# A change to a kernel

A Trainium2 kernel in Tile. Each change is traced through the code before it is run; then its result is given, and at the end why.

## The inputs

From the reference program:

~~~python
D_MODEL = 1024
BATCH = 1
SEQ = 512
DEPTH = 1
HEAD_DIM = 64
ROPE_THETA = 10000.0
RMS_EPS = 1e-6
NEG_INF = -1e30
Q_BLOCK = 64
A_HEADS = 8
IDX_HEADS = 8
IDX_DIM = 32
DSA_TOPK_MAX = 256
B_HEADS = 8
B_KV_HEADS = 2
B_GROUP = B_HEADS // B_KV_HEADS
CMP_LEN = 32
CMP_STRIDE = 16
CMP_HIDDEN = 128
SLC_LEN = 64
SLC_TOPN = 16
WINDOW = 512
N_GROUPS = 4
EXPERTS_PER_GROUP = 8
N_EXPERTS = N_GROUPS * EXPERTS_PER_GROUP
TOP_K_INNER = 2
D_EXPERT = 256
MOE_BLOCK = 256
IN_SPLITS = (A_HEADS * HEAD_DIM, HEAD_DIM, HEAD_DIM, IDX_HEADS * IDX_DIM, IDX_DIM, IDX_HEADS,
             B_HEADS * HEAD_DIM, 6 * B_KV_HEADS * HEAD_DIM, 3 * B_HEADS, D_MODEL, D_MODEL)
IN_WIDTH = sum(IN_SPLITS)
SPLIT_POINTS = tuple(int(v) for v in np.cumsum(IN_SPLITS)[:-1])
DEPTH_2 = 2
MIX_WIDTH = D_MODEL
ATT_WIDTH = MIX_WIDTH // 2
FOURIER_WIDTH = MIX_WIDTH - ATT_WIDTH
N_HEADS = 8
HEAD_DIM_2 = ATT_WIDTH // (2 * N_HEADS)
V_HEAD_DIM = 2 * HEAD_DIM_2
N_FGROUPS = 4
Q_BLOCK_2 = 128
def setup_inputs(seed=0):
    out = dict(first_inputs(seed))
    for name, value in second_inputs(seed + 1).items():
        if name != "x":
            out[name + "_2"] = value
    return out
def setup_inputs(seed=0):
    import zlib
    import numpy as np
    out = dict(_drawn_inputs(seed))
    spreads = {}
    factors = {'pe_k': 8.0,
     'b_group': 8.0,
     'b_expert': 8.0,
     'norm_final': 2.699,
     'ln_in_g_2': 5.126,
     'ln_in_b_2': 3.022,
     'subln_g_2': 38.45,
     'b_f_2': 34.529,
     'ln1_g_2': 3.953,
     'ln1_b_2': 3.587,
     'ln2_g_2': 3.871,
     'ln2_b_2': 10.131}
    for name, (base, spread) in spreads.items():
        noise = np.random.default_rng([zlib.crc32(name.encode()), seed]).standard_normal(out[name].shape)
        drawn = base * np.exp(spread * noise) if base else spread * noise
        out[name] = jnp.asarray(drawn.astype(out[name].dtype))
    for name, factor in factors.items():
        out[name] = (out[name] * factor).astype(out[name].dtype)
    return out
~~~

## The kernel

This version passes the check below. Parts that the changes do not touch are left out, as marked.

~~~python
import math
from contextlib import ExitStack
import numpy as np
import concourse.bass as bass
import concourse.tile as tile
from concourse import mybir
import concourse._compat as _compat
def _warn_once_fixed(msg, *args, **kwargs):
    kwargs.pop("level", None)
_compat.warn_once_per_call_stack = _warn_once_fixed
_compat.log.warn_once_per_call_stack = _warn_once_fixed
try:
    bass.log.warn_once_per_call_stack = _warn_once_fixed
# ... lines 14 to 17 left out
I32 = mybir.dt.int32
AF = mybir.ActivationFunctionType
OP = mybir.AluOpType
AX = mybir.AxisListType
PSUM = bass.MemoryType.PSUM
DRAM = bass.MemoryType.DRAM
T = 512
D = 1024
NT = 4
KT = 8
D_FF = 2816
NH2 = 8
ALPHA = 4.0 ** 0.25
NEG = -1e30
# ... lines 32 to 37 stand in the diff
    c["c_ident"] = np.eye(128, dtype=np.float32)
    c["c_ones2"] = (i[:, None] // 64 == i[None, :] // 64).astype(np.float32)
    a = 2.0 * np.pi * ((i[:, None] * i[None, :]) % 128) / 128.0
    c["c_chan"] = (np.stack([np.cos(a), np.sin(a)], 1) / 256.0).astype(np.float32)
    t, s = np.arange(T), np.arange(258)
    a = 2.0 * np.pi * ((t[:, None] * s[None, :]) % T) / T
    c["c_seq"] = np.stack([np.cos(a), np.sin(a)], 0).astype(np.float32)
    slope = 2.0 ** -(np.arange(NH2) + 1.0)
# ... lines 46 to 72 left out
    c["c_causal"] = np.stack([up, up.T], 1).astype(np.float32) * np.float32(NEG)
    n = np.arange(32)
    q = np.arange(T).reshape(NT, 128)
    hid = (16 * n[None, None, :] + 31 > q[:, :, None]) | (n == 31)
    c["c_cmpq"] = (hid.transpose(1, 0, 2) * np.float32(NEG)).astype(np.float32)
    c["c_cmpk"] = (hid.transpose(2, 0, 1) * np.float32(-1e35)).astype(np.float32)
# ... lines 79 to 89 stand in the diff
        nc = self.nc
        self.cst = ctx.enter_context(tc.tile_pool(name="cst", bufs=1))
        self.w = ctx.enter_context(tc.tile_pool(name="w", bufs=1))
        self.pp = ctx.enter_context(tc.tile_pool(name="pp", bufs=8, space=PSUM))
        self.dr = ctx.enter_context(tc.tile_pool(name="dr", bufs=2, space=DRAM))
        self.hd = self.dr.tile([T, D], F32, name="hd", bufs=1)
        self.ident = self.cst.tile([128, 128], F32, name="ident")
        nc.sync.dma_start(self.ident, I["c_ident"])
# ... lines 98 to 101 left out
        self.mhalf = self.cst.tile([128, 1], F32, name="mhalf")
        nc.vector.memset(self.mhalf, -0.5)
    def bank(self, name="b"):
        return self.pp.tile([128, 512], F32, tag="b", name=name)
    def mm(self, out, a, b, start, stop):
        self.nc.tensor.matmul(out, a, b, start=start, stop=stop)
        self.pe += b.free_size() * (0.425e-3 if b.dtype == F32R else 1.7e-3)
        while self.queue and self.queue[0][0] <= self.pe:
            self.queue.pop(0)[1]()
        for e in [e for e in self.dq if e[0] <= self.pe]:
            self.now(e)
# ... lines 113 to 117 left out
        for _ in gen:
            pass
    def weave(self, chain, fill, ratio):
        live, owed = True, 0.0
        def step():
            nonlocal live, owed
            try:
                rest = next(fill)
# ... lines 126 to 130 left out
        for need in chain:
# ... lines 132 to 135 left out
            elif need is not None:
# ... lines 137 to 139 left out
                if key not in self.done:
                    self.drain()
# ... lines 142 to 151 left out
    def later(self, lag, f, t):
        self.queue.append((self.pe + lag, f, t))
    def flush(self, tiles=NT):
        while self.queue and self.queue[0][2] < tiles:
            self.queue.pop(0)[1]()
    def after(self, lag, f):
        self.dq.append((self.pe + lag, f))
        return self.dq[-1]
# ... lines 160 to 163 left out
    def drain(self):
        while self.dq:
            self.now(self.dq[0])
# ... lines 167 to 174 left out
        nc.scalar.activation(e, out, AF.Exp, scale=-1.0)
        nc.vector.tensor_mul(e, e, v)
        nc.vector.scalar_tensor_tensor(out, e, -1.0, out, op0=OP.add, op1=OP.add)
    def split(self, hi, lo, src, hi_eng=None, lo_eng=None):
        nc = self.nc
        e = hi_eng or nc.scalar
        if e is nc.scalar:
            nc.scalar.activation(hi, src, AF.Copy)
        else:
            e.tensor_copy(hi, src)
        (lo_eng or nc.vector).tensor_sub(lo, src, hi.bitcast(F32))
    def pool(self, name, bufs=1, side="right"):
        cm = self.tc.tile_pool(name=name, bufs=bufs, side=side, reuse_waits="tile")
        p = cm.__enter__()
        return p, lambda: cm.__exit__(None, None, None)
    def wtile(self, src, kn, cols):
        raw, hi, lo = (self.wbuf(n, [128, kn, cols]) for n in "rhl")
        self.nc.sync.dma_start(raw, src)
        self.turns += self.share
        eng = None
        if self.turns >= 1.0:
            self.turns -= 1.0
            eng = self.nc.gpsimd
        self.split(hi, lo, raw, hi_eng=eng and (self.nc.vector, None)[TUNE["hv"]], lo_eng=eng)
        return hi, lo
    WB = {"r": 2, "h": 4, "l": 4}
# ... lines 201 to 220 left out
        kt = w2d.shape[0] // 128
        def f(c):
            return (*self.wtile(w2d[:, c:c + 128].rearrange("(k p) n -> p k n", p=128), kt, 128), c)
        yield from self.gemm_tiles([lambda c=c: f(c) for c in cols], xh, xl, sink, halves)
# ... lines 225 to 234 left out
    def gemmM(self, w2d, xh, xl, korder, sink, head=None):
        late = TUNE["lgm"]
        kt = len(korder)
        for c in range(2):
# ... lines 239 to 257 left out
            rest = []
# ... lines 259 to 266 left out
    def row_bcast(self, pool, src, n, name):
        t = pool.tile([128, n], F32, tag=name, name=name, bufs=1)
        self.nc.sync.dma_start(t, src.rearrange("(o n) -> o n", o=1).to_broadcast([128, n]))
        return t
    def rstd(self, pool, var, scale, eps):
        nc = self.nc
        v = pool.tile([128, 1], F32, tag="rs_v", name="rs_v")
        nc.vector.tensor_scalar(v, var, scale, eps, op0=OP.mult, op1=OP.add)
# ... lines 275 to 285 stand in the diff
        nc = self.nc
        for f in range(0, KT, 4):
            ps = self.bank("tp")
            for j in range(4):
                nc.tensor.transpose(ps[:, j * 128:(j + 1) * 128], x[:, (f + j) * 128:(f + j + 1) * 128], self.ident)
            p = ps.rearrange("p (j t) -> p j t", j=4)
            s = (slice(None), slice(f, f + 4), slice(t * 128, (t + 1) * 128))
            nc.scalar.activation(hh[s], p, AF.Copy)
            nc.vector.tensor_sub(hl[s], p, hh[s].bitcast(F32))
    def rms_norm(self, pool, out, x, g):
        nc = self.nc
        j = pool.tile([128, D], F32, tag="rn_j", name="rn_j")
        ss = pool.tile([128, 1], F32, tag="rn_s", name="rn_s")
        nc.scalar.activation(j, x, AF.Square, accum_out=ss)
        rs = self.rstd(pool, ss, 1.0 / D, 1e-6)
        nc.vector.scalar_tensor_tensor(out, x, rs, g, op0=OP.mult, op1=OP.mult)
    def first_norm(self):
        nc, I = self.nc, self.I
        hT = self.new_hT()
        p, close = self.pool("a", 2)
# ... lines 306 to 313 left out
    def rope_tables(self, rt):
        nc, I = self.nc, self.I
# ... lines 316 to 319 left out
        pf = rt.tile([128, T], F32, tag="t2", name="pf")
# ... lines 321 to 323 left out
            c, s = (rt.tile([128, T], F32, name=f"{x}{n}") for x in "cs")
# ... lines 325 to 341 left out
    def mixer1(self, hT):
        nc, I = self.nc, self.I
        hh, hl, hclose = hT
# ... lines 345 to 350 left out
        VS = pers.tile([128, NT, 5, 128], F32R, name="VS")
# ... lines 352 to 369 left out
        rt, rclose = self.pool("rt")
        ix, iclose = self.pool("ix")
# ... lines 372 to 379 left out
        def put(x, n, f, row, rows, ts, scale=None, src0=0, eng=nc.vector):
# ... lines 381 to 397 left out
        def rope(n, x1, x2, tab, r1, r2, row, ts, scale=None):
            m = ts.stop - ts.start
            C, S = tab
# ... lines 401 to 466 left out
        kt, k2 = k_tiles()
# ... lines 468 to 470 left out
        self.drain()
# ... lines 472 to 634 left out
        def queries(n):
            yield from self.gemm_tiles(pair_tiles(W_IN[n], 64, (n, 0)) + pair_tiles(W_IN[n] + 256, 64, (n, 1)),
                                       hh, hl, sink)
            self.drain()
# ... lines 639 to 648 left out
    def attend1(self, hT, DR, B, top_k):
        nc, I = self.nc, self.I
        hh, hl, hclose = hT
# ... lines 652 to 654 left out
        bias = [ap.tile([128, 8, 66], F32R, name=f"b2{n}") for n in range(3)]
# ... lines 656 to 686 left out
                s = ap.tile([128, 8, 32], F32, tag="cs", name="cs")
# ... lines 688 to 773 left out
                    pl = ap.tile([128, T], F32R, tag="pl", name="pl", bufs=TUNE["eb"])
# ... lines 775 to 792 left out
        def gates():
            def sink(n, ps, ts):
                st = ap.tile([128, T], F32, tag="gst", name="gst", bufs=2)
# ... lines 796 to 798 left out
        def units():
# ... lines 800 to 809 left out
        def chain():
            for n, need in enumerate(units()):
                yield need
                if n % TUNE["ev"] == 0:
                    yield next(top_k, None)
        self.weave(chain(), gates(), TUNE["at"])
        hclose()
        aclose()
    def merge(self, DR):
# ... lines 819 to 824 stand in the diff
        o = {}
        for n in ("ob", "oa"):
            lo = op.tile([128, 4, T], F32R, name=n + "l")
            hi = op.tile([128, 4, T], F32R, name=n + "h")
            for k in range(0, 4, 2):
                a = slice(k, k + 2)
                raw = self.wbuf("r", [128, 2, T])
                nc.sync.dma_start(raw, DR[n].rearrange("(k p) t -> p k t", p=128)[:, a])
# ... lines 833 to 835 left out
        for c in range(0, KT, 4):
            acc = {}
            for n, wn in (("ob", "w_br_b"), ("oa", "w_br_a")):
                for q in range(c, c + 4, 2):
                    wt = self.wtile(I[wn][0][:, q * 128:(q + 2) * 128].rearrange("(k p) n -> p k n", p=128), 4, 256)
                    for j in (q, q + 1):
# ... lines 842 to 845 left out
                        g = sg.tile([128, T], F32, tag="g" + n, name="g", bufs=5 if n == "ob" else 2)
                        nc.sync.dma_start(g, DR["g"][j + (8 if n == "ob" else 0)])
                        nc.scalar.activation(g, g, AF.Sigmoid)
                        nc.vector.tensor_mul(g, ps, g)
                        if n == "ob":
                            acc[j] = g
                        else:
                            nc.gpsimd.tensor_add(g, g, acc[j])
# ... lines 854 to 898 stand in the diff
        e = slice(e, e + 1) if isinstance(e, int) else bass.ds(e, 1)
# ... lines 900 to 936 stand in the diff
        wr = rp.tile([128, KT, 2, 36], F32R, name="wr")
        bias = tl(36)
        for src, b, a, n in (("w_group", "b_group", 0, 4), ("w_expert", "b_expert", 4, 32)):
            nc.gpsimd.dma_start(raw[:, :, a:a + n], I[src][0].rearrange("(k p) n -> p k n", p=128))
            nc.gpsimd.dma_start(bias[:, a:a + n], I[b].to_broadcast([128, n]))
        self.split(wr[:, :, 0], wr[:, :, 1], raw)
        k = mp.tile([128, 312], F32, name="c_moe")
        nc.gpsimd.dma_start(k, I["c_moe"])
        self.iota = mp.tile([128, 256], F32, name="iota")
        nc.gpsimd.dma_start(self.iota, I["c_iota"])
        tri = rp.tile([128, 2, 128], F32R, name="tri")
# ... lines 948 to 1054 stand in the diff
            S = wp.tile([128, NT, ns], F32R, tag="S", name="S")
            for t in range(NT):
                nc.vector.tensor_scalar(S[:, t], self.iota[:, :ns], pos[:, 0, t:t + 1], None, op0=OP.is_equal)
# ... lines 1058 to 1075 stand in the diff
                for t in range(NT):
                    self.mm(ps[:m, q * 6:q * 6 + 6], S[:, t, q * m:(q + 1) * m], V[:, t], t == 0, t == NT - 1)
            s = wp.tile([128, np_, 6], F32, tag="si", name="si")[:m]
            w = wp.tile([128, 6, np_], F32, tag="sw", name="sw", bufs=3)[:m]
            idx = wp.tile([128, np_], I32, tag="ix", name="ix", bufs=3)[:m]
            nc.vector.tensor_copy(s, ps[:m, :6 * np_].rearrange("p (q n) -> p q n", n=6))
            nc.vector.tensor_tensor(w[:, 1], s[:, :, 5], eh, op=OP.is_equal)
            nc.vector.tensor_scalar(w[:, 2], w[:, 1], -1.0, 1.0, op0=OP.mult, op1=OP.add)
            nc.vector.tensor_add(w[:, 3:5].rearrange("p a q -> p q a"), s[:, :, 1:5:2], s[:, :, 2:5:2])
# ... lines 1085 to 1091 stand in the diff
        def fold(out, ps, odd):
            r, s = (slice(64, 128), slice(0, 64)) if odd else (slice(0, 64), slice(64, 128))
            t = wp.tile([128, 512], F32, tag="t", name="t", bufs=3)
            nc.scalar.activation(t[r], ps[s], AF.Copy)
# ... lines 1096 to 1103 stand in the diff
                    self.mm(ps, a, lo[:, i], False, u == 3 and i == 1)
            fold(gu, ps, odd)
        def mid(gu, w, m):
            s = wp.tile([128, 256], F32, tag="s", name="s")[:m]
            nc.scalar.activation(s, gu[:m, :256], AF.Silu)
            nc.vector.scalar_tensor_tensor(s, gu[:m, 256:], w, s, op0=OP.mult, op1=OP.mult)
            return s
        def turn(s, m):
            ps = self.bank()
            for k in range(2):
                nc.tensor.transpose(ps[:, k * m:(k + 1) * m], s[:, k * 128:(k + 1) * 128], self.ident[:m, :m])
            A = wp.tile([128, 2, m // 64, 2, 64], F32R, tag="A", name="A")
            p = ps[:, :2 * m].rearrange("p (k e s) -> p k e s", k=2, s=64)
            for k in range(2):
                nc.scalar.activation(A[:, k, :, 0], p[:, k], AF.Copy)
                nc.vector.tensor_sub(A[:, k, :, 1], p[:, k], A[:, k, :, 0].bitcast(F32))
            return A
        def down(A, e, Y, odd, unit):
            for c in range(2):
                hi, lo = unit("d", c)
                ps = self.bank()
                for k in range(2):
                    a = A[:, k, e].rearrange("p x s -> p (x s)")
                    self.mm(ps, a, hi[:, k], k == 0, False)
# ... lines 1128 to 1142 stand in the diff
        got = {}
        self.run(chunk(0))
        prev = None
        for p in range(17):
# ... lines 1147 to 1149 left out
            if p < 16:
                X, w, idx = got[c]
                gu = wp.tile([128, 512], F32, tag="gu", name="gu")
                next(nxt, None)
                up(X, 2 * (p % 2), gu, False, unit)
                next(nxt, None)
                next(nxt, None)
            if prev:
                A = turn(prev[0], 128)
            if p < 16:
                up(X, 2 * (p % 2) + 1, gu, True, unit)
# ... lines 1161 to 1167 stand in the diff
                scatter(Y, prev[1], 128)
            if p % 2 or p == 16:
                self.run(nxt)
            prev = (s, idx[:, p % 2:p % 2 + 1]) if p < 16 else None
        blk = mp.tile([128, 1], F32, name="blk")
        nc.vector.memset(blk, 0.0)
        eid = mp.tile([1, 1], I32, name="eid")
        n = nc.values_load(self.nblk[0:1, 0:1], min_val=0, max_val=16)
        with tc.For_i(0, n, 1):
            le = wp.tile([128, 32], F32, tag="le", name="le")
            eb = wp.tile([128, 1], F32, tag="eb", name="eb")
            nc.vector.tensor_scalar(le, self.cum, blk, None, op0=OP.is_le)
            nc.vector.tensor_reduce(eb, le, axis=AX.X, op=OP.add)
# ... lines 1181 to 1229 stand in the diff
        hh = p.tile([128, KT, T], F32R, name="hTh")
        hl = p.tile([128, KT, T], F32R, name="hTl")
        return hh, hl, close
    def ffn(self, l, hT, last=None):
        nc, I = self.nc, self.I
        hh, hl, hclose = hT
        fp, fclose = self.pool("ffn")
        NP = D_FF // 128
        ah = fp.tile([128, NP, T], F32R, name="ah")
        al = fp.tile([128, NP, T], F32R, name="al")
        sp, sclose = self.pool("ffs", 3)
# ... lines 1241 to 1258 left out
        nh = self.norm_gemm(I["w_down_2"][l], lambda k, a: ah[:, k, a], lambda k, a: al[:, k, a], list(range(NP)),
# ... lines 1260 to 1262 left out
    def norm_gemm(self, w, xh, xl, korder, g, b, last=None, head=None):
        nc, tc = self.nc, self.tc
        nh = self.new_hT() if last is None else None
        sp, close = self.pool("ng", 2)
        rp, rclose = self.pool("r", side="left")
        r = rp.tile([128, NT, D], F32, name="r")
        hd = self.hd.rearrange("(t p) d -> p t d", p=128)
# ... lines 1270 to 1288 left out
                def f():
                    self.to_T(r[:, t], nh[0], nh[1], t)
                    if t == NT - 1:
                        rclose()
# ... lines 1293 to 1299 left out
        nc, I = self.nc, self.I
        hh, hl, hclose = hT
# ... lines 1302 to 1304 left out
        mp, mclose = self.pool("m2m")
        fh, fl = (mp.tile([128, NT, T], F32R, name=n) for n in ("fTh", "fTl"))
        ah, al = (mp.tile([128, NT, T], F32R, name=n) for n in ("aTh", "aTl"))
        ap, aclose = self.pool("m2")
        sp, sclose = self.pool("m2s", 2)
        self.ln_exp()
        lp = sp.tile([128, 4, 32], F32, name="lp", bufs=1)
# ... lines 1312 to 1315 left out
        nc.vector.tensor_reduce(ls, lj, axis=AX.X, op=OP.add)
# ... lines 1317 to 1433 left out
                    ph, pl = (vp.tile([128, T], F32R, tag=n, name=n, bufs=TUNE["p2"]) for n in ("ph", "pl"))
# ... lines 1435 to 1449 left out
            v, c = (vp.tile([128, T], F32, tag=n, name=n, bufs=TUNE["e2"]) for n in ("e0", "e1"))
# ... lines 1451 to 1506 left out
        wo, head, korder = I["w_o_2"][l], [], [4, 5, 6, 7, 0, 1, 2, 3]
# ... lines 1508 to 1517 left out
        nh = self.norm_gemm(wo, xh, xl, korder, I["ln1_g_2"][l], I["ln1_b_2"][l], head=head)
# ... lines 1519 to 1521 left out
        nc, I = self.nc, self.I
        mh, ml = (ap.tile([128, 4, 2, 128], F32R, name=n, bufs=1) for n in ("mh", "ml"))
        raw = self.wbuf("r", [128, 6, 128])
# ... lines 1525 to 1535 left out
        nc, I = self.nc, self.I
# ... lines 1537 to 1540 left out
            hi, lo = (ap.tile([128, NT, 258], F32R, name=f"t{x}{i}") for x in "hl")
# ... lines 1542 to 1601 left out
    arrays, I = {}, {}
# ... lines 1603 to 1605 left out
        I[name] = nc.dram_tensor(f"in_{name}_dram", a.shape, mybir.dt.from_np(a.dtype), kind="ExternalInput").ap()
# ... lines 1607 to 1611 left out
~~~

## The check

Each version is built for the chip and then run in the instruction-level simulator with its race detector on. The run must end, and the outputs must be finite and agree with the reference within bounds. A version can fail by a data race, a semaphore race, a deadlock, NaN or inf, wrong values, a read of memory that it has not written, or a refusal by the build. The simulator fills memory that was never written with NaN and refuses most reads of bytes that still belong to an earlier tile. Tile gives a tile its slot at its first write; tiles of one tag take their slots in the order in which the code first writes them, while other ready work may be reordered; a deadlock over slots is found when the kernel is built.

## Change 1, to the kernel above

~~~diff
--- before.py
+++ after.py
@@ -32,6 +32,7 @@
 W_IN = {"qa": 0, "ka": 512, "va": 576, "qi": 640, "ki": 896, "wi": 928, "qb": 936, "k_cmp": 1448, "v_cmp": 1576,
         "k_slc": 1704, "v_slc": 1832, "k_win": 1960, "v_win": 2088, "gb": 2216, "gate_a": 2240, "gate_b": 3264}
 LN_EXP = "natural_log_exp_and_others"
+EXPERTS = np.arange(32).reshape(2, 2, 8).transpose(0, 2, 1).reshape(32)
 def constants():
     c = {}
     i = np.arange(128)
@@ -79,11 +80,11 @@
     c["c_iota"] = np.tile(np.arange(256, dtype=np.float32), (128, 1))
     c["c_tri"] = np.stack([up, np.ones_like(up)], 1).astype(np.float32)
     e = np.arange(32)
-    row = np.concatenate([np.arange(4) - 100, e - 100, 64 * e, np.repeat(64 * np.arange(1, 8), 32)])
+    row = np.concatenate([np.arange(4) - 100, e - 100, 64 * np.argsort(EXPERTS), np.repeat(64 * np.arange(1, 8), 32)])
     c["c_moe"] = np.concatenate([np.tile(row, (128, 1)), 128 * np.arange(4)[None, :] + i[:, None] + 1,
-                                 2 * np.arange(16)[None, :] + i[:, None] // 64], 1).astype(np.float32)
+                                 EXPERTS.reshape(16, 2).T[i // 64]], 1).astype(np.float32)
     return c
-TUNE = {"pl": 4.0, "wl": 2.0, "rl": 5.5, "ql": 4.0, "lgm": 8, "shb": 2, "st": 6.0, "sb": 2, "head": 1, "ou": 1, "e2": 3, "p2": 3, "late2": 2, "hv": 0, "pp": 0, "cr": 0, "fp": 2.0, "sh2": 1.0, "mid": 8, "m2": 1.2, "qe": "sync", "y0": {("S", 3): 10.0}, "sh1": 0.5, "cq": 2.5, "o1": [3, 2, 1, 0], "o2": [3, 2, 1, 0], "ix": 1.0, "late": 2, "eb": 3, "ev": 3, "at": 0.5, "tk": 0.0}
+TUNE = {"pl": 4.0, "wl": 2.0, "rl": 5.5, "ql": 4.0, "lgm": 8, "shb": 2, "st": 6.0, "sb": 2, "head": 1, "ou": 1, "e2": 3, "p2": 3, "late2": 2, "hv": 0, "pp": 0, "cr": 0, "fp": 2.0, "sh2": 1.0, "mid": 8, "m2": 1.2, "qe": "sync", "y0": {("S", 3): 10.0}, "sh1": 0.5, "cq": 2.5, "o1": [3, 2, 1, 0], "o2": [3, 2, 1, 0], "ix": 1.0, "late": 2, "eb": 3, "ev": 3, "at": 0.5, "tk": 0.0, "tl": 3.0, "lp": [352], "fu": (2,), "ah": 4, "pf": 2.5}
 class Kernel:
     def __init__(self, ctx, tc, I):
         self.ctx, self.tc, self.nc, self.I = ctx, tc, tc.nc, I
@@ -275,11 +276,11 @@
         r = pool.tile([128, 1], F32, tag="rs_r", name="rs_r")
         nc.gpsimd.tensor_tensor(r, v, self.mhalf, op=OP.pow)
         return r
-    def layer_norm(self, pool, out, r, st, g, b):
+    def layer_norm(self, pool, out, r, st, g, b, eps=1e-5):
         nc = self.nc
         mv = pool.tile([128, 2], F32, tag="ln_m", name="ln_m")
         nc.vector.bn_aggr(mv, st)
-        rs = self.rstd(pool, mv[:, 1:2], 1.0, 1e-5)
+        rs = self.rstd(pool, mv[:, 1:2], 1.0, eps)
         nc.vector.scalar_tensor_tensor(r, r, mv[:, 0:1], g, op0=OP.subtract, op1=OP.mult)
         nc.vector.scalar_tensor_tensor(out, r, rs, b, op0=OP.mult, op1=OP.add)
     def to_T(self, x, hh, hl, t):
@@ -819,6 +820,9 @@
         nc, I, tc = self.nc, self.I, self.tc
         h2, self.h2close = self.pool("h2")
         self.H2 = H2h, H2l = [h2.tile([128, NT, D], F32R, name=n) for n in ("H2h", "H2l")]
+        self.mp, self.mclose = self.pool("moe")
+        self.wx, self.wxclose = self.pool("wx")
+        self.moe_units()
         mp, mclose = self.pool("mg")
         mh, ml = (mp.tile([128, KT, T], F32R, name=n) for n in ("mh", "ml"))
         op, oclose = self.pool("o", side="left")
@@ -854,45 +858,68 @@
                             self.split(mh[:, j], ml[:, j], g)
         sgclose()
         oclose()
-        nh = self.new_hT()
+        tp, tclose = self.pool("rt", side="left")
+        R = self.router(tp)
         rp, rclose = self.pool("r", side="left")
         r = rp.tile([128, NT, D], F32, name="r")
         nc.sync.dma_start(r, I["x"][0].rearrange("(t p) d -> p t d", p=128))
         hd = self.hd.rearrange("(t p) d -> p t d", p=128)
-        sp, sclose = self.pool("sp")
-        g = self.row_bcast(sp, I["norm_ffn"][0], D, "g")
-        xs = {}
+        g = self.row_bcast(rp, I["norm_ffn"][0], D, "g")
+        nc.vector.tensor_scalar(g, g, 32.0, None, op0=OP.mult)
+        xg = rp.tile([128, NT, D], F32, name="xg")
+        ss = rp.tile([128, NT, 2], F32, name="ss")
+        def turn(t, c):
+            ps = self.bank("tp")
+            for j in range(4):
+                f = c * 512 + j * 128
+                nc.tensor.transpose(ps[:, j * 128:(j + 1) * 128], xg[:, t, f:f + 128], self.ident)
+            h, l = (rp.tile([128, 4, 128], F32R, tag="x" + n, name="x" + n, bufs=2) for n in "hl")
+            self.split(h.rearrange("p j t -> p (j t)"), l.rearrange("p j t -> p (j t)"), ps)
+            self.later(2.5, lambda: R.logits(t, c, h, l, rs[t]), t)
+        rs = {}
         def sink(t, c, ps):
             with tc.high_priority():
                 cs = slice(c * 512, (c + 1) * 512)
                 nc.vector.tensor_add(r[:, t, cs], r[:, t, cs], ps)
+                nc.vector.tensor_mul(xg[:, t, cs], r[:, t, cs], g[:, cs])
+                j = rp.tile([128, 512], F32, tag="rn_j", name="rn_j", bufs=1)
+                nc.scalar.activation(j, r[:, t, cs], AF.Square, accum_out=ss[:, t, c:c + 1])
+                rs[t] = None
                 if c:
+                    v = rp.tile([128, 1], F32, tag="rs_v", name="rs_v", bufs=2)
+                    rs[t] = rp.tile([128, 1], F32, tag="rs_r", name="rs_r", bufs=NT)
+                    nc.vector.tensor_scalar(v, ss[:, t, 0:1], ss[:, t, 1:2], D * 1e-6, op0=OP.add, op1=OP.add)
+                    nc.gpsimd.tensor_tensor(rs[t], v, self.mhalf, op=OP.pow)
                     nc.gpsimd.dma_start(hd[:, t], r[:, t])
-                    xs[t] = x = sp.tile([128, D], F32, tag="x", name="x", bufs=3)
-                    self.rms_norm(sp, x, r[:, t], g)
+            self.later(TUNE["tl"], lambda: turn(t, c), t)
             if c:
                 def f():
-                    x = xs.pop(t)
-                    self.to_T(x, nh[0], nh[1], t)
-                    self.split(H2h[:, t], H2l[:, t], x, lo_eng=nc.gpsimd)
-                    if t == NT - 1:
-                        rclose()
-                self.later(8.0, f, t)
+                    nc.scalar.activation(xg[:, t], xg[:, t], AF.Copy, scale=rs[t])
+                    self.split(H2h[:, t], H2l[:, t], xg[:, t], lo_eng=nc.gpsimd)
+                self.later(TUNE["tl"] + 1.0, f, t)
+        for n in range(self.MB["r"] - self.WB["r"]):
+            self.after(2.0 + TUNE["pf"] * n, self.fetch)
         self.gemmM(I["w_out"][0], lambda k, a: mh[:, k, a], lambda k, a: ml[:, k, a], list(range(KT)), sink)
-        sclose()
+        self.drain()
+        self.flush()
+        self.flush()
+        rclose()
         mclose()
-        return nh
-    def moe_units(self, wx):
+        R.places()
+        R.close = tclose
+        return R
+    def moe_units(self):
         I = self.I
         order = [("u", 0), ("u", 1)]
         for p in range(1, 16):
             order += [("u", 2 * p), ("u", 2 * p + 1), ("d", 2 * p - 2), ("d", 2 * p - 1)]
         order += [("d", 30), ("d", 31)]
-        self.units = []
+        self.units, self.whole = [], []
         for kind, e in order:
             for k in range(4 if kind == "u" else 2):
-                self.units.append(self.unit_src(kind, e, k))
-        self.raws, self.his, self.wx = {}, {}, wx
+                self.units.append(self.unit_src(kind, int(EXPERTS[e]), k))
+                self.whole.append(kind == "u" and k in TUNE["fu"])
+        self.raws, self.his = {}, {}
         self.fetched = self.prepared = self.used = 0
     def unit_src(self, kind, e, k):
         I = self.I
@@ -900,37 +927,51 @@
         if kind == "u":
             return I["w_gate_up"][0][e, k * 256:(k + 1) * 256].rearrange("o (k p) n -> p (o k) n", p=128)
         return I["w_down"][0][e, :, k * 512:(k + 1) * 512].rearrange("o (k p) n -> p (o k) n", p=128)
-    MB = {"r": 8, "h": 7, "l": 7}
-    AHEAD = 5
+    MB = {"r": 12, "h": 6, "l": 6}
     def mbuf(self, n, i):
-        own = i % self.MB[n] < self.WB[n]
-        if own:
+        more = self.MB[n] - self.WB[n]
+        if i % self.MB[n] >= (more if n == "r" else 0) and i % self.MB[n] < (self.MB[n] if n == "r" else self.WB[n]):
             return self.wbuf(n, [128, 2, 512])
-        return self.wx.tile([128, 2, 512], F32 if n == "r" else F32R, tag="x" + n, name="x" + n,
-                            bufs=self.MB[n] - self.WB[n])
+        return self.xbuf(n)
+    def xbuf(self, n):
+        return (self.wx if n == "r" else self.wy).tile([128, 2, 512], F32 if n == "r" else F32R, tag="x" + n,
+                                                       name="x" + n, bufs=self.MB[n] - self.WB[n])
     def fetch(self):
         i = self.fetched
         if i < len(self.units):
             self.raws[i] = self.mbuf("r", i)
             self.nc.sync.dma_start(self.raws[i], self.units[i])
             self.fetched += 1
-    def prepare(self):
-        i = self.prepared
-        if i < len(self.units):
-            raw, hi, lo = self.raws.pop(i), self.mbuf("h", i), self.mbuf("l", i)
-            self.split(hi, lo, raw, lo_eng=self.nc.gpsimd if i % 3 == 0 else None)
-            self.his[i] = hi, lo
-            self.prepared += 1
-            self.fetch()
+    def prepare(self, pool=False):
+        i, nc = self.prepared, self.nc
+        if i == len(self.units):
+            return
+        self.prepared += 1
+        raw = self.raws.pop(i)
+        if self.whole[i]:
+            self.his[i] = raw, None
+            return
+        j = i - sum(self.whole[:i])
+        self.his[i] = hi, lo = self.mbuf("h", j), self.mbuf("l", j)
+        n = 1024 if pool else TUNE["lp"][j % len(TUNE["lp"])]
+        raw, hi, lo = (x.rearrange("p k n -> p (k n)") for x in (raw, hi, lo))
+        nc.scalar.activation(hi, raw, AF.Copy)
+        hf = hi.bitcast(F32)
+        if n:
+            nc.gpsimd.tensor_sub(lo[:, 1024 - n:], raw[:, 1024 - n:], hf[:, 1024 - n:])
+        if n < 1024:
+            nc.vector.tensor_sub(lo[:, :1024 - n], raw[:, :1024 - n], hf[:, :1024 - n])
+        self.fetch()
     def next_unit(self):
         i = self.used
-        while self.prepared < min(len(self.units), i + 1 + self.AHEAD):
+        while self.prepared < min(len(self.units), i + 1 + TUNE["ah"]):
             self.prepare()
         self.used += 1
         return self.his.pop(i)
-    def route(self, nh, mp):
-        nc, I = self.nc, self.I
-        rp, rclose = self.pool("rt")
+    def used_up(self):
+        self.fetch()
+    def router(self, rp):
+        nc, I, mp = self.nc, self.I, self.mp
         names = (f"x{i}" for i in range(1000))
         tl = lambda *s: rp.tile([128, *s], F32, name=next(names))
         raw = tl(KT, 36)
@@ -948,107 +989,122 @@
         nc.gpsimd.dma_start(tri, I["c_tri"])
         i4, i32, e64, thr, tokc, self.ehalf = (k[:, a:b] for a, b in (
             (0, 4), (4, 36), (36, 68), (68, 292), (292, 296), (296, 312)))
-        bc = lambda x, n: x[:, :, None].to_broadcast([128, NT, n])
         bt = lambda x, n: x[:, None, :].to_broadcast([128, NT, n])
-        ps = self.bank()
-        lg = tl(NT, 36)
-        self.flush()
-        for t in range(NT):
-            o = ps[:, t * 72:(t + 1) * 72]
-            for kt in range(KT):
-                for x in nh[:2]:
-                    self.mm(o, x[:, kt, t * 128:(t + 1) * 128], wr[:, kt].rearrange("p a b -> p (a b)"),
-                            kt == 0 and x is nh[0], kt == KT - 1 and x is nh[1])
-        p = ps[:, :288].rearrange("p (t a n) -> p t a n", t=NT, a=2)
-        nc.vector.tensor_add(lg, p[:, :, 0], bt(bias, 36))
-        nc.vector.tensor_add(lg, lg, p[:, :, 1])
-        def best(v, n, iot):
-            m, at = tl(NT), tl(NT)
-            eq, one = tl(NT, n), tl(NT, n)
-            nc.vector.tensor_reduce(m, v, axis=AX.X, op=OP.max)
-            nc.vector.tensor_tensor(eq, v, bc(m, n), op=OP.is_equal)
-            nc.vector.tensor_mul(eq, eq, bt(iot, n))
-            nc.vector.tensor_reduce(at, eq, axis=AX.X, op=OP.min)
-            nc.vector.tensor_tensor(one, bt(iot, n), bc(at, n), op=OP.is_equal)
-            return m, at, one
-        gm, _, og = best(lg[:, :, 0:4], 4, i4)
-        ge, z = tl(NT, 4), tl(NT)
-        nc.vector.tensor_sub(ge, lg[:, :, 0:4], bc(gm, 4))
-        nc.scalar.activation(ge, ge, AF.Exp)
-        nc.vector.tensor_scalar(og, og, -1.0, 1e30, op0=OP.add, op1=OP.mult)
-        e = tl(NT, 32)
-        for t in range(NT):
-            nc.vector.tensor_add(e[:, t].rearrange("p (g e) -> p g e", g=4),
-                                 lg[:, t, 4:].rearrange("p (g e) -> p g e", g=4),
-                                 og[:, t, :, None].to_broadcast([128, 4, 8]))
-        m1, a1, o1 = best(e, 32, i32)
-        nc.vector.scalar_tensor_tensor(e, o1, -3e30, e, op0=OP.mult, op1=OP.add)
-        m2, a2, o2 = best(e, 32, i32)
+        acc, lg, e, ge, gz = tl(NT, 36), tl(NT, 36), tl(NT, 32), tl(NT, 4), tl(NT)
+        m1, m2, a1 = tl(NT), tl(NT), tl(NT)
+        o12 = tl(2, NT, 32)
         ob = rp.tile([128, NT, 32], F32R, name="ob")
-        nc.vector.tensor_add(ob, o1, o2)
-        ps = self.bank()
-        rank, count = ps[:, :128].rearrange("p (t e) -> p t e", t=NT), ps[:, 128:160]
-        for t in range(NT):
-            for u in range(t):
-                self.mm(rank[:, t], tri[:, 1], ob[:, u], u == 0, False)
-            self.mm(rank[:, t], tri[:, 0], ob[:, t], t == 0, True)
-        for t in range(NT):
-            self.mm(count, tri[:, 1], ob[:, t], t == 0, t == NT - 1)
-        nc.vector.tensor_reduce(z, ge, axis=AX.X, op=OP.add)
-        w = tl(2, NT)
-        nc.vector.tensor_sub(m2, m2, m1)
-        nc.scalar.activation(m2, m2, AF.Exp)
-        nc.vector.scalar_tensor_tensor(w[:, 0], m2, 1.0, z, op0=OP.add, op1=OP.mult)
-        nc.vector.reciprocal(w[:, 0], w[:, 0])
-        nc.vector.tensor_mul(w[:, 1], w[:, 0], m2)
+        before = rp.tile([128, NT + 1, 32], F32R, name="before")
+        nc.vector.memset(before.bitcast(F32)[:, 0], 0.0)
         self.V = V = mp.tile([128, NT, 6], F32R, name="V")
         nc.vector.tensor_copy(V[:, :, 0], tokc)
-        nc.vector.tensor_scalar(V[:, :, 5], a1, 100.0, None, op0=OP.add)
-        for a in range(2):
-            self.split(V[:, :, 1 + 2 * a], V[:, :, 2 + 2 * a], w[:, a], nc.vector)
-        ex = tl(7, 32)
-        nc.vector.tensor_tensor(ex, count[:, None, :].to_broadcast([128, 7, 32]),
-                                thr.rearrange("p (k e) -> p k e", k=7), op=OP.is_gt)
+        self.pos, self.pos2 = (mp.tile([128, 2, NT], F32, name=n) for n in ("pos", "pos2"))
         self.cum = cum = mp.tile([128, 32], F32, name="cum")
-        nb = tl(32)
-        nc.vector.tensor_reduce(nb, ex.rearrange("p k e -> p e k"), axis=AX.X, op=OP.add)
-        a, b = nb, tl(32)
-        for s in (1, 2, 4, 8, 16):
-            o = cum if s == 16 else b
-            nc.vector.tensor_copy(o[:, :s], a[:, :s])
-            nc.vector.tensor_add(o[:, s:], a[:, s:], a[:, :32 - s])
-            if s == 1:
-                a, b = b, tl(32)
-            else:
-                a, b = b, a
-        nblk = mp.tile([1, 1], I32, name="nblk")
-        nc.vector.tensor_copy(nblk, cum[0:1, 31:32])
-        self.nblk = nblk
-        start = tl(32)
-        nc.vector.memset(start[:, :1], 0.0)
-        nc.vector.tensor_copy(start[:, 1:], cum[:, :31])
-        nc.vector.tensor_scalar(start, start, 64.0, 1984.0, op0=OP.mult, op1=OP.add)
-        nc.vector.tensor_sub(start, start, e64)
-        row, big = tl(NT, 32), tl(NT, 32)
-        nc.vector.tensor_scalar(big, rank, 63.5, None, op0=OP.is_gt)
-        nc.vector.tensor_mul(big, big, bt(start, 32))
-        nc.vector.tensor_add(row, rank, bt(e64, 32))
-        nc.vector.tensor_add(row, row, big)
-        self.pos = mp.tile([128, 2, NT], F32, name="pos")
-        for a, o in enumerate((o1, o2)):
-            nc.vector.tensor_mul(big, o, row)
-            nc.vector.tensor_reduce(self.pos[:, a], big, axis=AX.X, op=OP.add)
-        rclose()
-    def experts(self, nh):
+        self.nblk = mp.tile([1, 1], I32, name="nblk")
+        def best(v, n, iot, m, at):
+            eq = rp.tile([128, 32], F32, tag="eq", name="eq", bufs=2)[:, :n]
+            nc.vector.tensor_reduce(m, v, axis=AX.X, op=OP.max)
+            nc.vector.scalar_tensor_tensor(eq, v, m, iot, op0=OP.is_equal, op1=OP.mult)
+            nc.vector.tensor_reduce(at, eq, axis=AX.X, op=OP.min)
+        def logits(t, c, h, l, rs):
+            ps = self.bank()
+            for j in range(4):
+                for x in (h, l):
+                    self.mm(ps[:, :72], x[:, j], wr[:, 4 * c + j].rearrange("p a b -> p (a b)"),
+                            j == 0 and x is h, j == 3 and x is l)
+            with self.tc.high_priority():
+                ac = acc[:, t]
+                if c == 0:
+                    nc.vector.tensor_copy(ac, ps[:, :36])
+                else:
+                    nc.vector.tensor_add(ac, ac, ps[:, :36])
+                nc.vector.tensor_add(ac, ac, ps[:, 36:72])
+                if c:
+                    choose(t, ac, rs)
+        def choose(t, ac, rs):
+            gm, at, a2 = (rp.tile([128, 1], F32, tag=n, name=n, bufs=2) for n in ("gm", "at", "a2"))
+            nc.vector.scalar_tensor_tensor(lg[:, t], ac, rs, bias, op0=OP.mult, op1=OP.add)
+            best(lg[:, t, 0:4], 4, i4, gm, at)
+            mask = rp.tile([128, 4], F32, tag="mask", name="mask", bufs=2)
+            nc.vector.tensor_scalar(mask, i4, at, NEG, op0=OP.not_equal, op1=OP.mult)
+            et = e[:, t]
+            nc.vector.tensor_add(et.rearrange("p (g e) -> p g e", g=4),
+                                 lg[:, t, 4:].rearrange("p (g e) -> p g e", g=4),
+                                 mask[:, :, None].to_broadcast([128, 4, 8]))
+            best(et, 32, i32, m1[:, t:t + 1], a1[:, t:t + 1])
+            nc.vector.tensor_scalar(o12[:, 0, t], i32, a1[:, t:t + 1], None, op0=OP.is_equal)
+            nc.vector.scalar_tensor_tensor(et, o12[:, 0, t], -3e30, et, op0=OP.mult, op1=OP.add)
+            best(et, 32, i32, m2[:, t:t + 1], a2)
+            nc.vector.tensor_scalar(o12[:, 1, t], i32, a2, None, op0=OP.is_equal)
+            nc.vector.tensor_add(ob[:, t], o12[:, 0, t], o12[:, 1, t])
+            nc.vector.tensor_add(before[:, t + 1], before[:, t].bitcast(F32), ob[:, t].bitcast(F32))
+            nc.vector.tensor_scalar(ge[:, t], lg[:, t, 0:4], gm, None, op0=OP.subtract)
+        rank, count = tl(NT, 32), tl(32)
+        big, row, prod = tl(NT, 32), tl(NT, 32), tl(2, NT, 32)
+        b2 = lambda x: x[:, None].to_broadcast([128, 2, NT, 32])
+        def places():
+            ps = self.bank()
+            f = lambda x: x.rearrange("p t e -> p (t e)")
+            self.mm(ps[:, :128], tri[:, 0], f(ob), True, False)
+            self.mm(ps[:, :128], tri[:, 1], f(before[:, :NT]), False, True)
+            self.mm(ps[:, 128:160], tri[:, 1], before[:, NT], True, True)
+            nc.scalar.activation(f(rank), ps[:, :128], AF.Copy)
+            nc.scalar.activation(count, ps[:, 128:160], AF.Copy)
+            with self.tc.high_priority():
+                nc.vector.tensor_scalar(big, rank, 63.5, 1e4, op0=OP.is_gt, op1=OP.mult)
+                nc.vector.tensor_add(row, rank, bt(e64, 32))
+                nc.vector.tensor_add(row, row, big)
+                nc.vector.tensor_mul(prod, o12, b2(row))
+                nc.vector.tensor_reduce(self.pos, prod, axis=AX.X, op=OP.add)
+        def rest():
+            z = tl(NT)
+            nc.scalar.activation(ge, ge, AF.Exp)
+            nc.vector.tensor_reduce(z, ge, axis=AX.X, op=OP.add)
+            w = tl(2, NT)
+            nc.vector.tensor_sub(m2, m2, m1)
+            nc.scalar.activation(m2, m2, AF.Exp)
+            nc.vector.scalar_tensor_tensor(w[:, 0], m2, 1.0, z, op0=OP.add, op1=OP.mult)
+            nc.vector.reciprocal(w[:, 0], w[:, 0])
+            nc.vector.tensor_mul(w[:, 1], w[:, 0], m2)
+            nc.vector.tensor_scalar(V[:, :, 5], a1, 100.0, None, op0=OP.add)
+            for a in range(2):
+                self.split(V[:, :, 1 + 2 * a], V[:, :, 2 + 2 * a], w[:, a], nc.vector)
+            ex = tl(7, 32)
+            nc.vector.tensor_tensor(ex, count[:, None, :].to_broadcast([128, 7, 32]),
+                                    thr.rearrange("p (k e) -> p k e", k=7), op=OP.is_gt)
+            nb = tl(32)
+            nc.vector.tensor_reduce(nb, ex.rearrange("p k e -> p e k"), axis=AX.X, op=OP.add)
+            a, b = nb, tl(32)
+            for s in (1, 2, 4, 8, 16):
+                o = cum if s == 16 else b
+                nc.vector.tensor_copy(o[:, :s], a[:, :s])
+                nc.vector.tensor_add(o[:, s:], a[:, s:], a[:, :32 - s])
+                if s == 1:
+                    a, b = b, tl(32)
+                else:
+                    a, b = b, a
+            nc.vector.tensor_copy(self.nblk, cum[0:1, 31:32])
+            start = tl(32)
+            nc.vector.memset(start[:, :1], 1e4 - 64.0)
+            nc.vector.tensor_scalar(start[:, 1:], cum[:, :31], 64.0, 1e4 - 64.0, op0=OP.mult, op1=OP.add)
+            row2 = tl(NT, 32)
+            nc.vector.tensor_add(row2, rank, bt(start, 32))
+            nc.vector.scalar_tensor_tensor(row2, big, 0.0, row2, op0=OP.is_gt, op1=OP.mult)
+            nc.vector.tensor_mul(prod, o12, b2(row2))
+            nc.vector.tensor_reduce(self.pos2, prod, axis=AX.X, op=OP.add)
+            nc.vector.tensor_scalar(self.pos2, self.pos2, 1e4, None, op0=OP.subtract)
+        class R:
+            pass
+        R.logits, R.places, R.rest, R.close = logits, places, rest, None
+        return R
+    def experts(self, R):
         nc, I, tc = self.nc, self.I, self.tc
-        wx, wxclose = self.pool("wx")
-        self.moe_units(wx)
-        mp, mclose = self.pool("moe")
-        for _ in range(self.MB["r"]):
+        mp = self.mp
+        self.wy, wyclose = self.pool("wy")
+        for _ in range(self.WB["r"]):
             self.fetch()
-        self.route(nh, mp)
-        nh[2]()
-        self.yt = yt = self.dr.tile([2 * T, D], F32, name="yt", bufs=1)
+        for _ in range(TUNE["ah"]):
+            self.prepare(True)
         wp, wclose = self.pool("mw", 2)
         H2, V = self.H2, self.V
         def choose(pos, ns):
@@ -1058,18 +1114,25 @@
                 nc.vector.scalar_tensor_tensor(S[:, t], self.iota[:, :ns], pos[:, 1, t:t + 1], S[:, t].bitcast(F32),
                                                op0=OP.is_equal, op1=OP.add)
             return S
-        def gather(S, ns):
+        def gather(S, ns, whole=()):
             X = wp.tile([128, KT, ns // 64, 2, 64], F32R, tag="X", name="X")
+            Xf = {}
             for kt in range(KT):
                 ps = self.bank()
                 for x in range(2):
                     for t in range(NT):
                         self.mm(ps[:, x * ns:(x + 1) * ns], H2[x][:, t, kt * 128:(kt + 1) * 128], S[:, t],
                                 t == 0, t == NT - 1)
-                nc.scalar.activation(X[:, kt].rearrange("p e x s -> p x e s"),
-                                     ps[:, :2 * ns].rearrange("p (x e s) -> p x e s", x=2, s=64), AF.Copy)
-                yield X
-            yield X
+                p = ps[:, :2 * ns].rearrange("p (x e s) -> p x e s", x=2, s=64)
+                if kt // 2 in whole:
+                    f = wp.tile([128, ns // 64, 64], F32, tag=f"Xf{kt}", name="Xf")
+                    Xf[kt] = f
+                    nc.scalar.activation(f, p[:, 0], AF.Copy)
+                    nc.vector.tensor_add(f, f, p[:, 1])
+                else:
+                    nc.scalar.activation(X[:, kt].rearrange("p e x s -> p x e s"), p, AF.Copy)
+                yield X, Xf
+            yield X, Xf
         def slot_info(S, eh, np_, m):
             ps = self.bank()
             for q in range(np_):
@@ -1085,7 +1148,6 @@
             nc.vector.tensor_mul(w[:, 3:5], w[:, 1:3], w[:, 3:5])
             nc.vector.tensor_add(w[:, 0], w[:, 3], w[:, 4])
             nc.vector.tensor_scalar(w[:, 1], s[:, :, 0], 0.0, 4095.0, op0=OP.is_equal, op1=OP.mult)
-            nc.vector.scalar_tensor_tensor(w[:, 1], w[:, 2], 512.0, w[:, 1], op0=OP.mult, op1=OP.add)
             nc.vector.scalar_tensor_tensor(w[:, 1], s[:, :, 0], -1.0, w[:, 1], op0=OP.add, op1=OP.add)
             nc.vector.tensor_copy(idx, w[:, 1])
             return w[:, 0], idx
@@ -1096,8 +1158,14 @@
             nc.vector.tensor_add(out[r], ps[r], t[r])
         def up(X, e, gu, odd, unit):
             ps = self.bank()
+            X, Xf = X
             for u in range(4):
                 hi, lo = unit("u", u)
+                if lo is None:
+                    for i in range(2):
+                        self.mm(ps[:64], Xf[2 * u + i][:, e], hi[:, i], False, False)
+                    self.used_up()
+                    continue
                 for i in range(2):
                     a = X[:, 2 * u + i, e].rearrange("p x s -> p (x s)")
                     self.mm(ps, a, hi[:, i], u == 0 and i == 0, False)
@@ -1128,15 +1196,19 @@
                     self.mm(ps, a, lo[:, k], False, k == 1)
                 fold(Y[:, c * 512:(c + 1) * 512], ps, odd)
         def scatter(Y, idx, m):
-            nc.gpsimd.indirect_dma_start(out=yt, out_offset=bass.IndirectOffsetOnAxis(ap=idx, axis=0),
-                                         in_=Y[:m], in_offset=None, bounds_check=2 * T - 1, oob_is_err=False)
+            nc.gpsimd.indirect_dma_start(out=self.hd, out_offset=bass.IndirectOffsetOnAxis(ap=idx, axis=0),
+                                         in_=Y[:m], in_offset=None, bounds_check=T - 1, oob_is_err=False,
+                                         compute_op=OP.add)
         def chunk(c):
             pos = wp.tile([128, 2, NT], F32, tag="pc", name="pc")
             nc.vector.tensor_scalar(pos, self.pos, -256.0 * c, None, op0=OP.add)
             S = choose(pos, 256)
             yield
+            if c == 0:
+                R.rest()
+                R.close()
             w, idx = slot_info(S, self.ehalf[:, 2 * c:2 * c + 2], 2, 128)
-            for X in gather(S, 256):
+            for X in gather(S, 256, TUNE["fu"]):
                 yield
             got[c] = X, w, idx
         unit = lambda kind, k: self.next_unit()
@@ -1161,7 +1233,7 @@
                 s = mid(gu, w[:, p % 2:p % 2 + 1], 128)
                 next(nxt, None)
             if prev:
-                Y = wp.tile([128, D], F32, tag="Y", name="Y")
+                Y = wp.tile([128, D], F32, tag="Y", name="Y", bufs=1)
                 for e in range(2):
                     down(A, e, Y, e, unit)
                     next(nxt, None)
@@ -1181,49 +1253,56 @@
             nc.vector.tensor_copy(eid, eb[0:1])
             e = nc.values_load(eid[0:1, 0:1], engines=[mybir.EngineType.SP], min_val=0, max_val=31)
             off = wp.tile([128, 1], F32, tag="off", name="off")
-            nc.vector.tensor_scalar(off, blk, 64.0, 2048.0, op0=OP.mult, op1=OP.add)
+            nc.vector.tensor_scalar(off, blk, 64.0, None, op0=OP.mult)
             pos = wp.tile([128, 2, NT], F32, tag="pc", name="pc")
-            nc.vector.tensor_scalar(pos, self.pos, off, None, op0=OP.subtract)
+            nc.vector.tensor_scalar(pos, self.pos2, off, None, op0=OP.subtract)
             S = choose(pos, 64)
             w, idx = slot_info(S, eb[:64], 1, 64)
             for X in gather(S, 64):
                 pass
             def unit(kind, k):
-                return self.wtile(self.unit_src(kind, e, k), 2, 512)
+                raw, hi, lo = (self.xbuf(n) for n in "rhl")
+                nc.sync.dma_start(raw, self.unit_src(kind, e, k))
+                self.split(hi, lo, raw)
+                return hi, lo
             gu = wp.tile([128, 512], F32, tag="gu", name="gu")
             up(X, 0, gu, False, unit)
             A = turn(mid(gu, w, 64), 64)
-            Y = wp.tile([128, D], F32, tag="Y", name="Y")
+            Y = wp.tile([128, D], F32, tag="Y", name="Y", bufs=1)
             down(A, 0, Y, False, unit)
             scatter(Y, idx, 64)
             nc.vector.tensor_scalar(blk, blk, 1.0, None, op0=OP.add)
         wclose()
-        mclose()
-        wxclose()
+        wyclose()
+        self.wxclose()
+        self.mclose()
         self.h2close()
     def first_out(self):
         nc, I = self.nc, self.I
         nh = self.new_hT()
-        p, close = self.pool("fo", 2)
+        p, close = self.pool("fo", 2, side="left")
         gf = self.row_bcast(p, I["norm_final"], D, "gf")
         g = self.row_bcast(p, I["ln_in_g_2"], D, "g")
         b = self.row_bcast(p, I["ln_in_b_2"], D, "b")
         for t in range(NT):
             a = slice(t * 128, (t + 1) * 128)
-            x, y, z = (p.tile([128, D], F32, tag=n, name=n, bufs=3) for n in "xyz")
+            x = p.tile([128, D], F32, name="x", bufs=NT)
             nc.sync.dma_start(x, self.hd[a])
-            nc.sync.dma_start(y, self.yt[a])
-            nc.sync.dma_start(z, self.yt[T + t * 128:T + (t + 1) * 128])
-            nc.gpsimd.tensor_add(y, y, z)
-            nc.vector.tensor_add(x, x, y)
-            self.rms_norm(p, x, x, gf)
+            j = p.tile([128, D], F32, tag="rn_j", name="rn_j")
+            ss, q = (p.tile([128, 1], F32, tag=n, name=n) for n in ("ss", "q"))
+            nc.scalar.activation(j, x, AF.Square, accum_out=ss)
+            nc.vector.tensor_scalar(q, ss, 1e-5 / D, 1e-11, op0=OP.mult, op1=OP.add)
+            nc.vector.tensor_mul(x, x, gf)
             st = p.tile([128, 2, 6], F32, tag="ln_s", name="ln_s")
             for c in range(2):
                 nc.vector.bn_stats(st[:, c], x[:, c * 512:(c + 1) * 512])
-            self.layer_norm(p, x, x, st, g, b)
+            self.layer_norm(p, x, x, st, g, b, q)
             nc.gpsimd.dma_start(self.hd[a], x)
-            self.to_T(x, nh[0], nh[1], t)
-        close()
+            if t < 2:
+                self.to_T(x, nh[0], nh[1], t)
+            else:
+                self.later(4.0 * (t - 1), lambda x=x, t=t: self.to_T(x, nh[0], nh[1], t), t)
+        self.later(8.0, close, NT - 1)
         return nh
     def new_hT(self):
         p, close = self.pool("hT", side="left")
~~~

### Trace

1. The diff in order.
- `EXPERTS` and `c_moe`: expert order, `e64`, `ehalf`; the width stays 4+32+32+224+4+16 = 312.
- `TUNE`: new keys `tl, lp, fu, ah, pf`.
- `layer_norm`: `eps` may be an AP.
- `merge`: pools `moe` and `wx` open early; pool `rt` and the router run inside it; new tiles `xg`, `ss`, `xh`/`xl`, `rs_r`; ten early fetches; `hT` and pool `sp` go.
- Units: `whole` units, `MB` 12/6/6, pool `wy`, split shares.
- `route` becomes `router`, with `logits`, `choose`, `places`, `rest`; `pos2` and `before` are new.
- `experts`: `Xf` tiles, fp32 matmuls, scatter-add into `hd`, `Y` with one buffer, loop units from `xbuf`.
- `first_out`: norm folded, `to_T` and `close` deferred.

2. Expert order. `reshape(2,2,8).transpose(0,2,1)` gives 0,8,1,9,...,7,15,16,24,...,23,31. `64 * argsort(EXPERTS)` is each expert's slot start by real number: expert 8 gets 64. `EXPERTS.reshape(16,2).T[i // 64]` gives partition half and pair: pair 0 is 0 below and 8 above. `V[:, :, 5]` holds `a1 + 100`, the real number, so `is_equal` against `eh` matches. Weights are fetched by `int(EXPERTS[e])`. All three agree.

3. Does the scatter-add name a row twice? The Trainium skill's DMA page says that with accumulate a repeated destination index in one DMA keeps only one addend. One scatter covers pair p. Every pair joins groups 0 and 1 or groups 2 and 3, while both choices of a token lie in one group, because `mask` adds -1e30 to the others. A token appears at most once per scatter. Empty slots give 4095 + 0 - 1 = 4094, above `T - 1`, and are dropped. An overflow block has one expert, so it is unique too.

4. Are the accumulates ordered among themselves? The same page warns that an accumulate beside another access to the same bytes loses writes unless the earlier semaphore is awaited. Every access names the tile `self.hd`, among them the `hd[:, t]` stores, each `out=self.hd`, and the loads in `first_out`. Tile records these as write after write and read after write and emits the waits, across the loop as well. The base residual is in `hd` from the sink, so removing `yt` loses nothing.

5. Positions. `before[:, 0]` is zero, and `before[:, t+1]` adds `ob[:, t]`. `tri[:,0]` over all of `ob` plus `tri[:,1]` over `before[:, :NT]` equals the old nested sum; `count` uses `before[:, NT]`. The count group starts after the rank group has ended in that bank, so clearing its bits harms nothing. Rank 63 gives `64*slot + 63`; rank 64 adds 1e4, beyond 256·7 + 255. Overflow: rank 64 gives 64 + 64·cum + 1e4 - 64, minus 1e4, which is 64·cum, and `off` is 64·blk. Other tokens stand at -1e4 and match no iota value.

6. Can `choose(t+1)` be traced before `choose(t)` and read an unwritten `before[:, t+1]`? `mm` pops the queue, so `logits` can nest. One `logits` advances `pe` by 8·72·0.425e-3 = 0.245. In a flush, turns run at one `pe` value and push `logits` due 2.5 later; four of them advance only 0.98, so none nests there. Inside the gemm, for c = 1, a queued `f` due at tl + 1 lies between turns, and each 512-wide F32R matmul advances 0.218. Sink spacing lies in omitted `gemmM` lines. Three products for even one k give 0.65, above 0.245. The printed lines show no inversion.

7. Order on `xg`. For c = 1, `turn` is queued before `f`, and `turn` calls `nc.tensor.transpose` directly, so nothing is popped within it. The transposes read the unscaled rows, and `f` then scales in place. `rs[t]` is read when the lambda runs; only c = 1 uses it, after its sink has set it. With g·32 and v = Σ + D·1e-6, v^-0.5·32 is the old rstd. `lg = acc·rs + bias` has a legal [P,1] scalar.

8. Buffers of units. `more` is 10 for r. Fetches 0 to 9 in `merge` take `xr`, so `self.wy` is not needed yet. `experts` fetches 10 and 11 from `wbuf`, then prepares 0 to 3. Unit 2 is whole and keeps its raw. Preparing 3 calls `fetch` for 14: live `xr` tiles are 2, 4 to 9, 12, 13, then 14, ten in all. When a whole unit's index is 10 or 11 mod 12, a later fetch from tag r can wait for it. Unit 10 is the first such unit: order 0-3 is u0, 4-7 is u1, 8-11 is u2, so its k = 2. Its matmuls read `raw` 10, already loaded, and `Xf`; neither depends on the waiting DMA. The wait ends after `up` uses unit 10. h and l count by `j`, skipping whole units, with at most five held ahead of six slots.

9. Whole matmul. `Xf[kt]` for kt 4 and 5 is fp32 [128, 4, 64], the hi and lo halves summed from `p[:, 0]` and `p[:, 1]`. `hi[:, i]` is fp32 [128, 512]. The output is `ps[:64]`, with start false after u = 0 wrote all 128 rows; it adds to the hi half, and `fold` adds both halves. `X[:, 4:6]` is unwritten but unread, since `up` continues. In the loop `whole=()` and `lo` is set, so all of X is written and read.

10. Space in `merge` after `oclose`, in bytes: w 40960, H2 32768, wx 40960, mg 32768, r pool 16384+16384+4096+2048+8192+224 = 47328, rt about 13856, moe about 2656, ident and mhalf 544. The sum is 211840, against about 208 KiB. The four omitted constant lines have about 1,000 left.

11. Space in `experts`: 40960 + 32768 + 2656 + 40960 + 544 + wy 16384 = 134272; mw is X 32768, Xf 4096, S 8192, t 6144, gu 4096, s 2048, A 4096, Y 4096, small about 1024, so 66560. The sum is 200832. If rt's 13856 counted throughout, 214688 would exceed the limit. `R.close()` comes in `chunk(0)` before `gather` makes X, so rt's space is free when X is first written. This closes only if pool space is taken per tile and not for the whole pool at once.

12. Pool stacks. Right: h2, moe, wx, wy, mw close in reverse order. Left: rt, then r, which closes first. `first_out` puts `fo` above `hT` and closes it after the last `to_T`, as `norm_gemm` does with its left `r` pool.

13. `first_out` arithmetic. LN of rs·x·gf with eps 1e-5 equals LN of x·gf with eps 1e-5·(ss/D + 1e-6), which is `q`. The four `x` buffers cover the deferred transposes.

14. Weighing. The arithmetic, the indices and the slots close. The riskiest new access is the accumulate into `hd`, closed by the pairing in `EXPERTS` and the shared tile `self.hd`. What stays open is space, in steps 10 and 11, where the margin is thin. A pass is forecast, with a build refusal over space as the main alternative.

Verdict before the run: it passes the check (chance of passing: 69 in 100).

### Result

The version was refused by the build.

~~~text
ValueError: Not enough space for pool "mw" with 64.84375 kb per partition, max_allocated=0 in MemoryType.SB. There was 62.6875 kb per partition left
  Pool allocated at kernel.py:189
  line 1688, in kernel: blocks_kernel(tc, I, out)
  line 1664, in blocks_kernel: with ExitStack() as ctx:
~~~

## Trying a fix

Step 11 named this: `mw` is charged whole, 64.84375 kb, at its opening, with 62.6875 kb left because `rt`, about 13856 bytes, stays open until `R.close()` inside `chunk(0)`. Closing `rt` before `mw` opens supplies the missing 2208 bytes without shrinking any tile.

~~~diff
--- before.py
+++ after.py
@@ -1106,4 +1106,6 @@
         for _ in range(TUNE["ah"]):
             self.prepare(True)
+        R.rest()
+        R.close()
         wp, wclose = self.pool("mw", 2)
         H2, V = self.H2, self.V
@@ -1205,7 +1207,4 @@
             S = choose(pos, 256)
             yield
-            if c == 0:
-                R.rest()
-                R.close()
             w, idx = slot_info(S, self.ehalf[:, 2 * c:2 * c + 2], 2, 128)
             for X in gather(S, 256, TUNE["fu"]):
~~~

With `rt` gone, about 76.2 kb should stand free against 64.84375 kb. `R.rest` reads only router tiles and writes `V`, `cum`, `nblk` and `pos2` in `moe`, so it needs nothing from `mw`. `rt` is the top left pool by then, so its close is in order. The risk is a second fault that the refusal hid, in the deferred turns, the unit slots or the accumulating scatter. Chance of passing: 77 in 100.

The patched version passed the check.

The run confirms that closing `rt` before `mw` opens ends the refusal, and that no second fault showed in the check; the patched version was not run on a chip. The patch cures the fault. It gives up tracing `R.rest()` after the first `choose`, inside `chunk(0)`. `R.rest` does not read only router tiles, as the forecast had it: it also reads `thr`, a slice of `k` in `moe`, and `cum` there, but nothing of `mw`, so moving it was sound. Another place was `X`: in a chunk its `kt` 4 and 5 parts, 4096 bytes a buffer, are neither written nor read.

## Why change 1 failed

The build reserves a pool whole, every tag times its buffers, beside all pools open at that line; the refusal itself shows this. Before the change `route` ended with `rclose()`, and `experts` entered `mw` only after it, so `rt` and `mw` never stood open together. The size of `mw` did not grow: the change adds 4096 bytes of `Xf` tiles and takes away one 4096-byte buffer of `Y`.

On a chip. The build refuses this version, so no program exists and nothing reaches a chip.

The trace in hindsight. Step 11 went wrong. It formed the decisive sum, 214688 against about 208 KiB, then set it aside because "`R.close()` comes in `chunk(0)` before `gather` makes X", on the condition that space "is taken per tile and not for the whole pool at once". That condition was assumed, and step 14 still forecast a pass.

The printed order in `experts` was enough to show that both pools overlap: `wp, wclose = self.pool("mw", 2)` is entered before `chunk(0)` can reach `R.close()`. With a sum over the limit on that overlap, the refusal was the likelier outcome. The patched version removes the overlap and passes with every tile of `mw` at its old size.

The estimates were close: 66560 for `mw` against 66400 by the message, and 148128 in use against about 148,600. Step 9 saw that `X[:, 4:6]` is unwritten and unread, but did not count it as 4096 wasted bytes per buffer, 8192 in all. Step 10's sum for `merge` is not contradicted, as the refusal names the later pool.

To carry over. When a change holds an older pool open past the opening of a new one, add the new pool's full size, every tag times its buffers, to all pools open at that line. A close that comes before the new pool's large tile is written does not help; it has to come before the new pool is opened.
